# A change to a kernel

A Trainium2 kernel in raw Bass. Each change is traced through the code before it is run; then its result is given, and at the end why.

## The inputs

From the reference program:

~~~python
D_MODEL = 1024
BATCH = 1
SEQ = 512
DEPTH = 1
ROPE_THETA = 10000.0
NORM_EPS = 1e-6
GN_EPS = 1e-5
RET_HEADS = 4
RET_DK = 64
RET_DV = 128
RET_CHUNK = 128
NSA_HEADS = 8
NSA_KV_HEADS = 2
NSA_DK = 64
NSA_GROUP = NSA_HEADS // NSA_KV_HEADS
CMP_BLOCK = 32
CMP_STRIDE = 16
CMP_HID = 256
SLC_BLOCK = 64
SLC_TOPK = 16
SLC_LOCAL = 2
WINDOW = 512
NSA_QBLOCK = 128
SEL_BIG = 1e9
NEG = -1e30
D_RET = RET_HEADS * RET_DV
D_NSA = NSA_HEADS * NSA_DK
D_MIX = D_RET + D_NSA
RET_QK = RET_HEADS * RET_DK
NSA_KV = NSA_KV_HEADS * NSA_DK
NSA_GATES = 3 * NSA_HEADS
SPLITS = [RET_QK, RET_QK, D_RET, D_RET, D_NSA] + [NSA_KV] * 6 + [NSA_GATES]
IN_COLS = sum(SPLITS)
D_FF = 2816
CONV_WIDTH = 3
MIX_WIDTH = D_MODEL
HGRN_WIDTH = MIX_WIDTH // 2
CONV_WIDTH_2 = MIX_WIDTH - HGRN_WIDTH
HGRN_HEAD_DIM = 128
HGRN_HEADS = HGRN_WIDTH // HGRN_HEAD_DIM
CONV_GROUPS = 4
CONV_GROUP_DIM = CONV_WIDTH_2 // CONV_GROUPS
CONV_TAPS = 3
CHUNK = 64
IN_COLS_2 = 4 * HGRN_WIDTH + 3 * CONV_WIDTH_2
def setup_inputs(seed=0):
    out = dict(first_inputs(seed))
    for name, value in second_inputs(seed + 1).items():
        if name != "x":
            out[name + "_2"] = value
    return out
def setup_inputs(seed=0):
    import zlib
    import numpy as np
    out = dict(_drawn_inputs(seed))
    spreads = {}
    factors = {'ret_gn_w': 2.928,
     'cmp_k_pos': 44.85,
     'cmp_v_pos': 4.394,
     'norm_ffn_post': 3.514,
     'norm1_w_2': 6.204,
     'hgrn_onorm_w_2': 25.125,
     'conv_onorm_w_2': 64.0,
     'norm2_w_2': 22.139,
     'final_norm_w_2': 7.759}
    for name, (base, spread) in spreads.items():
        noise = np.random.default_rng([zlib.crc32(name.encode()), seed]).standard_normal(out[name].shape)
        drawn = base * np.exp(spread * noise) if base else spread * noise
        out[name] = __import__('jax').numpy.asarray(drawn.astype(out[name].dtype))
    for name, factor in factors.items():
        out[name] = (out[name] * factor).astype(out[name].dtype)
    return out
~~~

## The kernel

This version passes the check below. Parts that the changes do not touch are left out, as marked.

~~~python
from contextlib import ExitStack
import numpy as np
import concourse.bass as bass
from concourse import mybir
F32 = mybir.dt.float32
F32R = mybir.dt.float32r
U32 = mybir.dt.uint32
I32 = mybir.dt.int32
ACT = mybir.ActivationFunctionType
ALU = mybir.AluOpType
AX = mybir.AxisListType.X
P = 128
D = 1024
S = 512
NT = S // P
# ... lines 16 to 24 left out
DK = 64
# ... lines 26 to 30 left out
GROUP = 8
NGRP = P // GROUP
PH, PK, TOPK = 8, 128, 16
PHASES = [("win", 24), ("cmp", 8), ("ada", 6 * NK), ("wout", 8), ("up", 2 * NF), ("down", NF),
          ("win2", 28), ("wout2", 8), ("query", 16), ("experts", 2 * P)]
FIRST = {}
# ... lines 37 to 41 left out
def constants():
# ... lines 43 to 64 left out
    cols["iota"] = np.tile(i.astype(f), (P, 1))
# ... lines 66 to 86 left out
def build(nc, d):
    const_at, n_const = offsets(CONST_COLS)
    param_at, n_param = offsets(PARAM_COLS)
    with ExitStack() as ctx:
# ... lines 91 to 97 left out
        def sem(name):
            if name not in sems:
                sems[name] = ctx.enter_context(nc.semaphore(name))
            return sems[name]
        CON, PAR = sb("CON", n_const), sb("PAR", n_param)
        X = sb("X", NT * D)[:, :].rearrange("p (t n) -> p t n", t=NT)
# ... lines 104 to 106 left out
        RAW = sb("RAW", RING * CW)[:, :].rearrange("p (r n) -> p r n", r=RING)
# ... lines 108 to 113 left out
        A = sb("A", 22528)
        PS = ctx.enter_context(nc.psum_tensor("PS", [P, 8, 512], F32))
        def con(name):
            o, w = const_at[name]
            return CON[:, o:o + w]
# ... lines 119 to 122 left out
        def misc(n):
            used_misc[0] += n
            assert used_misc[0] <= 1024
            return MISC[:, used_misc[0] - n:used_misc[0]]
        ident = con("ident")
        sumsq, rstd = misc(4), misc(4)
        def wait(eng, s, v):
            if not (isinstance(v, int) and v <= 0):
                eng.wait_ge(sem(s), v)
        phase = {"pe": 0, "act": 0, "dve": 0}
        def barrier(eng, who):
            phase[who] += 1
            eng.drain().then_inc(sem("phase_ended"), 1)
            eng.wait_ge(sem("phase_ended"), 3 * phase[who])
        def link_for(eng, name):
            count = [0]
            def link(ins):
                count[0] += 1
                ins.then_inc(sem(name), 1)
                eng.wait_ge(sem(name), count[0])
            return link
# ... lines 144 to 153 left out
        def split_high(act, c, w=CW):
# ... lines 155 to 157 left out
            wait(act, "chunk_used", number(c, 1 - RING))
            nc.scalar.activation(WHr[:, slot(c), 0:w], RAW[:, slot(c), 0:w], ACT.Copy).then_inc(sem("high_done"), 1)
        def split_low(dve, c, w=CW):
# ... lines 161 to 163 left out
            nc.vector.tensor_tensor(WLr[:, slot(c), 0:w], RAW[:, slot(c), 0:w], WH[:, slot(c), 0:w],
                                    ALU.subtract).then_inc(sem("low_done"), 1)
# ... lines 166 to 188 left out
        def mm_n1(pe, c, L, first, final):
            pe.wait_ge(sem("low_done"), number(c, 1))
            for t in range(NT):
                ts = slice(t * P, (t + 1) * P)
                for h in range(2):
                    hs = slice(h * 512, (h + 1) * 512)
# ... lines 195 to 198 left out
        JUNK = A[:, 4096:5120]
        TMP = A[:, 5120:6144].rearrange("p (r n) -> p r n", r=2)
# ... lines 201 to 203 left out
        def rms_act(act, link, src, tag, n=NT):
            for t in range(n):
                ins = nc.scalar.activation(JUNK if len(src(t).shape) == 2 else JUNK.rearrange("p (a b) -> p a b", a=2),
# ... lines 207 to 209 left out
            ins.then_inc(sem("rms_squares"), 1)
            act.wait_ge(sem("rms_mean"), NORMS.index(tag) + 1)
            nc.scalar.activation(rstd, rstd, ACT.Sqrt).then_inc(sem("rms_root"), 1)
        def rms_dve(dve, link, tag):
            dve.wait_ge(sem("rms_squares"), NORMS.index(tag) + 1)
            nc.vector.tensor_scalar(rstd, sumsq, 1.0 / D, EPS, ALU.mult, ALU.add).then_inc(sem("rms_mean"), 1)
# ... lines 216 to 224 left out
        def turn_dve(dve, link, tag, scale, bias=None, ready=None):
            for k in range(NK):
                n = NK * TURNS.index(tag) + k
                dve.wait_ge(sem("tile_turned"), n + 1)
                wait(dve, "tile_high", n - 1)
                sc = scale(k)
                if sc is None:
                    ins = nc.vector.tensor_copy(TMP[:, k % 2, :], PS[:, k, :])
                elif bias is None:
                    ins = nc.vector.tensor_scalar(TMP[:, k % 2, :], PS[:, k, :], sc, None, ALU.mult)
                else:
                    ins = nc.vector.tensor_scalar(TMP[:, k % 2, :], PS[:, k, :], sc, bias(k), ALU.mult, ALU.add)
                ins.then_inc(sem("tile_scaled"), 1)
                dve.wait_ge(sem("tile_high"), n + 1)
                link(nc.vector.tensor_tensor(HLr[:, k, :], TMP[:, k % 2, :], HH[:, k, :], ALU.subtract))
        def turn_act(act, tag):
            for k in range(NK):
                act.wait_ge(sem("tile_scaled"), NK * TURNS.index(tag) + k + 1)
                nc.scalar.activation(HHr[:, k, :], TMP[:, k % 2, :], ACT.Copy).then_inc(sem("tile_high"), 1)
        def norm_turn(eng, who, tag, link=None, scale=None, bias=None):
# ... lines 245 to 258 left out
        def add_normed(eng, who, tag, link=None):
# ... lines 260 to 272 left out
        PJ = A[:, 0:NT * IN_COLS].rearrange("p (t n) -> p t n", t=NT)
# ... lines 274 to 278 left out
        RT = R1.rearrange("p (k t) -> p k t", k=8)
        QT = R2.rearrange("p (k t) -> p k t", k=8)
        KT = A[:, o2:o2 + 2048].rearrange("p (k t) -> p k t", k=4)
# ... lines 282 to 288 left out
        def rope_dve(link):
            for t in range(NT):
                for o, n in ((RQ, 8), (NQ, 8), (KSL, 2), (KWN, 2)):
                    src = PJ[:, t, o:o + n * DK].rearrange("p (h x) -> p h x", x=DK)
# ... lines 293 to 318 left out
        CT = PJ[:, 0, RQ:RQ + 512], PJ[:, 1, RQ:RQ + 512]
# ... lines 320 to 322 left out
        gates = misc(NT * 24).rearrange("p (t g h) -> p t g h", t=NT, g=3)
# ... lines 324 to 326 left out
        nmax, zsum = misc(64), misc(64)
        units = [(b, t, h) for b in range(2) for t in range(NT) for h in range(NH)]
        GT = A[:, 0:NF * S].rearrange("p (k t) -> p k t", k=NF)
        CV = A[:, NF * S:NF * S + 2048].rearrange("p (r t) -> p r t", r=4)
        GSHr = over("A", "GSH", NF * S + 2048, 2048, F32R).rearrange("p (r t) -> p r t", r=4)
        GSLr = over("A", "GSL", NF * S + 4096, 2048, F32R).rearrange("p (r t) -> p r t", r=4)
        GSH = GSHr.bitcast(F32)
        CA = misc(8)
        CABr = over("HH", "CAB", 2048, 2048, F32R).rearrange("p (s k n) -> p s k n", s=2, k=NK)
        CAB = CABr.bitcast(F32)
        MOD = misc(32)
        MASKr = over("A", "MASK", o3 + 4640, 2 * P, F32R).rearrange("p (s n) -> p s n", s=2)
# ... lines 339 to 343 left out
        def reg(n, k=4):
            return A[:, n * 2048:(n + 1) * 2048].rearrange("p (k t) -> p k t", k=k)
        HQ, HF, HG, HV, CB, CC, CX = (reg(n) for n in range(7))
        HK, SC8, SC9 = reg(7), reg(8), reg(9)
        RST = A[:, 20992:22528]
        LEVEL = RST[:, 0:1024].bitcast(U32).rearrange("p (n t) -> p n t", n=8)
        STATE = RST.rearrange("p (c h n) -> p c h n", c=3, h=4)
        lb, oml, lbt = misc(4), misc(4), misc(12)
        eb = misc(16)
# ... lines 353 to 375 stand in the diff
        GE = A[:, 18432:19456].rearrange("p (r t) -> p r t", r=2)
        WF = A[:, 19456:20480].rearrange("p (r t) -> p r t", r=2)
        YA = X
        ffc = par("ffconv").rearrange("p (m w) -> p m w", w=3)
        def flat(r):
            return r.rearrange("p k t -> p (k t)")
        def experts(eng, step):
            cx = FIRST["experts"]
            step((cx, 0, 0), 0, 0, True, False)
            with eng.Fori(0, (NGRP - 2) // 2) as i:
# ... lines 386 to 391 left out
        dr = d
        @block.sync
        def _(sp):
            def load(c, src, w=CW):
                v = number(c, 1 - RING)
                wait(sp, "low_done", v)
                dst = RAW[:, slot(c), 0:w]
                if len(src.shape) == 3:
                    dst = dst.rearrange("p (a b) -> p a b", a=src.shape[1])
                sp.dma_start(dst, src).then_inc(sem(f"raw_landed{slot(c)}"), 16)
            win = dr["w_in"].rearrange("(q k p) n -> q p k n", q=4, p=P)
# ... lines 403 to 430 left out
            def step(c, g8, b, u, v):
                n = 0
                g = g8 // GROUP if isinstance(g8, int) else group_of(c)
                for half in range(2):
                    if u:
                        for m in range(4 * half, 4 * half + 4):
                            load(plus(c, n), dr["peer_u"][g8 + m])
# ... lines 438 to 446 left out
        def _(pool):
            xt = dr["x"].rearrange("(t p) n -> p t n", p=P)
            pool.dma_start(X, xt).then_inc(sem("x_landed"), 16)
            pool.dma_start(CON[:, :], dr["const"]).then_inc(sem("const_landed"), 16)
            pool.dma_start(PAR[:, :], dr["param"]).then_inc(sem("param_landed"), 16)
            pool.dma_start(ROW[:, :], dr["nm_post"].partition_broadcast(P)).then_inc(sem("row_landed"), 16)
            for g in range(2):
                pool.dma_start(GATE[:, g, :], dr["bada_gate"][g].partition_broadcast(P)).then_inc(sem("gb_landed"), 16)
            pool.wait_ge(sem("phase_ended"), 3 * 2)
            pool.dma_start(DEC, dr["decay"].rearrange("p (h x) -> p h x", h=RH)).then_inc(sem("decay_landed"), 16)
            pool.wait_ge(sem("phase_ended"), 3 * 4)
            pool.dma_start(W2, dr["cmp_w2"].rearrange("w (f p) n -> p w f n", p=P)).then_inc(sem("w2_landed"), 16)
            pool.dma_start(POS, dr["cmp_pos"]).then_inc(sem("w2_landed"), 16)
            pool.wait_ge(sem("phase_ended"), 3 * 10)
            pool.dma_start(ROW[:, :], dr["nf_post"].partition_broadcast(P)).then_inc(sem("row_landed"), 16)
            pool.wait_ge(sem("phase_ended"), 3 * 14)
            pool.dma_start(ROW[:, :], dr["final_w"].partition_broadcast(P)).then_inc(sem("row_landed"), 16)
            pool.dma_start(RST[:, 0:1024], dr["levels"].bitcast(F32)).then_inc(sem("levels_landed"), 16)
# ... lines 465 to 477 stand in the diff
            for n in range(LEAD):
                split_high(act, (n, 0, 0))
            act.wait_ge(sem("const_landed"), 16)
            act.wait_ge(sem("param_landed"), 16)
            act.wait_ge(sem("x_landed"), 16)
            norm_turn(act, "act", "pre1", link)
            for b in range(6):
# ... lines 485 to 489 left out
                for t in range(NT):
                    last = nc.scalar.activation(PJ[:, t, b * 512:b * 512 + w], PS[:, 4 * (b % 2) + t, 0:w], ACT.Copy)
# ... lines 492 to 496 left out
            for n in range(20):
                act.wait_ge(sem("head_turned"), n + 1)
                dst = RT[0:64, n, :] if n < 8 else QT[0:64, n - 8, :] if n < 16 else KT[0:64, n - 16, :]
                nc.scalar.activation(dst, PS[0:64, n % 8, :], ACT.Copy,
# ... lines 501 to 505 left out
            for w in range(2):
# ... lines 507 to 511 left out
                nc.scalar.activation(BLHr, BLK, ACT.Copy).then_inc(sem("blk_high"), 1)
# ... lines 513 to 515 left out
                for f in range(2):
                    for g in range(2):
                        src = PS[:, 2 + f, 32 * g:32 * g + 32]
# ... lines 519 to 531 left out
            nc.scalar.activation(E4, E4, ACT.Exp).then_inc(sem("cmp_exp"), 1)
# ... lines 533 to 537 left out
            for s in range(len(units) + 1):
                if s < len(units):
# ... lines 540 to 542 left out
                    wait(act, "at_turned", s - 1)
# ... lines 544 to 546 left out
                if u >= 0 and u % 2 == 0:
                    w = (units[u][1] + 1) * P
                    act.wait_ge(sem("at_turned"), u + 1)
                    wait(act, "at_pv", u - 1)
                    nc.scalar.activation(PT[:, u % 2, 0:w], PS[:, 2 + u % 2, 0:w], ACT.Copy).then_inc(sem("at_stored0"), 1)
# ... lines 552 to 554 left out
                elif v in (0, 1, 3, 4) and k == NK:
                    act.wait_ge(sem("chunk_used"), FIRST["ada"] + NK * (v + 1))
                    wait(act, "mod_taken", v)
# ... lines 558 to 580 left out
            for k in range(NF):
                if k == 0:
                    for m in range(3):
                        nc.scalar.activation(GSHr[:, m, :], GT[:, m, :], ACT.Copy).then_inc(sem("gt_high"), 1)
# ... lines 585 to 592 left out
            nc.scalar.activation(lbt[:, 4:12], lbt[:, 4:12], ACT.Exp).then_inc(sem("lb_exp"), 1)
            norm_turn(act, "act", "pre3", link)
            c0 = FIRST["win2"]
            for m in range(24):
                split_high(act, (c0 + m + LEAD, 0, 0))
                kind, n = m // 4, m % 4
                act.wait_ge(sem("chunk_used"), c0 + m + 1)
                src = PS[:, m % 4, :]
                if kind == 0:
                    ins = nc.scalar.activation(HQ[:, n, :], src, ACT.Copy)
                elif kind == 1:
                    nc.scalar.activation(HF[:, n, :], src, ACT.Sigmoid)
                    ins = nc.scalar.activation(HK[:, n, :], src, ACT.Sigmoid, scale=-1.0)
                elif kind == 2:
                    ins = nc.scalar.activation(HG[:, n, :], src, ACT.Silu)
                else:
                    ins = nc.scalar.activation((CB, CC, CX)[kind - 3][:, n, :], src, ACT.Copy)
                ins.then_inc(sem("p2_stored"), 1)
# ... lines 611 to 623 left out
            for n, m in enumerate(LEVELS):
# ... lines 625 to 627 left out
                nc.scalar.activation(e[:, :, 1, :], e[:, :, 1, :], ACT.Exp).then_inc(sem("lv_exp"), 1)
            barrier(act, "act")
            nc.scalar.activation(CC, CX, ACT.Exp)
            nc.scalar.activation(eb, flat(CX)[:, 127::128], ACT.Exp)
            act.wait_ge(sem("dk_diff"), 1)
            nc.scalar.activation(SC9, SC9, ACT.Exp).then_inc(sem("dk_exp"), 1)
            act.wait_ge(sem("kd_turned"), 1)
            for h in range(4):
                last = nc.scalar.activation(SC8[:, h, 0:384], PS[:, 4 + h, 0:384], ACT.Copy)
# ... lines 637 to 642 left out
            nc.scalar.activation(HHr[:, 0:4, :], SC8, ACT.Copy)
            nc.scalar.activation(HHr[:, 4:8, :], CB, ACT.Copy).then_inc(sem("y2_high"), 1)
# ... lines 645 to 650 left out
            for m in range(17):
                if m < 16:
                    split_high(act, (c0 + m + LEAD, 0, 0))
                    act.wait_ge(sem("chunk_used"), c0 + m + 1)
                    wait(act, "keys_scored", m - 1)
                    nc.scalar.activation(QE[:, m % 2, :], PS[:, m % 4, :], ACT.Copy).then_inc(sem("query_stored"), 1)
                if m >= 1:
                    n = m - 1
                    act.wait_ge(sem("keys_scored"), n + 1)
# ... lines 660 to 694 stand in the diff
                n = 0
                for half in range(2):
                    if u:
                        for m in range(4 * half, 4 * half + 4):
                            split_high(act, plus(c, n + LEAD))
                            act.wait_ge(sem("chunk_used"), number(c, n + 1))
# ... lines 701 to 712 left out
            rms_act(act, link, lambda t: X[:, t, :], "final")
        @block.vector
        def _(dve):
            link = link_for(dve, "dve_step")
# ... lines 717 to 729 left out
            for u in range(4 * RH):
# ... lines 731 to 733 left out
                if j == 0:
                    wait(dve, "rt_out", h - 1)
# ... lines 736 to 747 left out
            nc.vector.tensor_scalar(var, var, GN_EPS, None, ALU.add).then_inc(sem("gn_var"), 1)
# ... lines 749 to 759 left out
            for w in range(2):
                o = (KCM, VCM)[w]
                for t in range(NT):
                    src = PJ[:, t, o:o + 128].rearrange("p (g x) -> p g x", g=2).unsqueeze(2).to_broadcast([P, 2, 2, 64])
# ... lines 764 to 767 left out
                for jj in range(2):
                    for g in range(2):
                        ps = slice(64 * jj, 64 * jj + 64)
                        for half in range(2):
                            src = CT[g][ps, :].rearrange("p (n k j) -> p k n j", k=8, j=2)[:, :, half:half + 31, jj]
# ... lines 773 to 777 left out
                nc.vector.tensor_tensor(BLLr, BLK, BLH, ALU.subtract).then_inc(sem("blk_low"), 1)
                for q in range(4):
                    split_low(dve, (FIRST["cmp"] + 4 * w + q + LEAD, 0, 0))
                if w == 0:
                    dve.wait_ge(sem("kc_ready"), 1)
                    src = PS[0:64, 4, 0:64]
# ... lines 784 to 832 left out
            for s in range(len(units) + 2):
# ... lines 834 to 840 left out
                if 0 <= u < len(units) and u % 2 == 1:
                    w = (units[u][1] + 1) * P
                    dve.wait_ge(sem("at_turned"), u + 1)
                    wait(dve, "at_pv", u - 1)
# ... lines 845 to 849 left out
                elif v < 6 and k == NK and v % 3 == 2:
# ... lines 851 to 853 left out
                    nc.vector.tensor_tensor(g2, g2, PS[:, 6:8, :], ALU.add).then_inc(sem("mod_taken"), 1)
# ... lines 855 to 887 left out
            with dve.Fori(0, NF // 2) as i:
                for j in range(4):
                    split_low(dve, (cu + j + LEAD, i, 4))
                    dve.wait_ge(sem("up_tap"), i * 4 + (j + 1))
                    nc.vector.scalar_tensor_tensor(CV[:, j, 1:], PS[:, j, 0:S - 1], ffc[:, i * 4 + j, 1:2], CV[:, j, 1:],
                                                   ALU.mult, ALU.add).then_inc(sem("up_mid"), 1)
                    dve.wait_ge(sem("up_mid"), i * 4 + (j + 1))
                    nc.vector.scalar_tensor_tensor(CV[:, j, 2:], PS[:, j, 0:S - 2], ffc[:, i * 4 + j, 0:1], CV[:, j, 2:],
                                                   ALU.mult, ALU.add).then_inc(sem("up_conv"), 1)
# ... lines 897 to 919 left out
            nc.vector.tensor_tensor(lbt[:, 8:12], l1, lbt[:, 0:4], ALU.subtract).then_inc(sem("lb_shifted"), 1)
# ... lines 921 to 944 left out
            nc.vector.tensor_scalar(CC, PS[:, 0:4, :], 1.0 / P, EPS, ALU.mult, ALU.add).then_inc(sem("cv_mean"), 1)
# ... lines 946 to 970 left out
            for n, m in enumerate(LEVELS):
# ... lines 972 to 977 left out
                wait(dve, "lv_scores", 4 * n)
# ... lines 979 to 987 left out
            nc.vector.tensor_tensor(flat(SC9).rearrange("p (b x) -> p b x", x=P), b[:, :, P - 1:P].to_broadcast([P, 16, P]), b,
                                    ALU.subtract).then_inc(sem("dk_diff"), 1)
# ... lines 990 to 993 left out
            for c in range(3):
                dve.wait_ge(sem("kv_ready"), c + 1)
                for h in range(4):
# ... lines 997 to 999 left out
                    else:
                        last = nc.vector.scalar_tensor_tensor(STATE[:, c, h, :], STATE[:, c - 1, h, :],
                                                              eb[:, 4 * h + c:4 * h + c + 1], ps, ALU.mult, ALU.add)
# ... lines 1003 to 1005 left out
            nc.vector.tensor_scalar(SC9, PS[:, 4:8, :], 1.0 / P, EPS, ALU.mult, ALU.add).then_inc(sem("o_mean"), 1)
            dve.wait_ge(sem("o_root"), 1)
            link(nc.vector.reciprocal(SC9, SC9))
# ... lines 1009 to 1014 left out
            nc.vector.tensor_tensor(HLr[:, 0:4, :], SC8, HH[:, 0:4, :], ALU.subtract)
            nc.vector.tensor_tensor(HLr[:, 4:8, :], CB, HH[:, 4:8, :], ALU.subtract)
# ... lines 1017 to 1020 left out
            for t in range(NT):
                x2 = XN[:, t, :].rearrange("p (a b) -> p a b", a=2)
                link(nc.vector.tensor_tensor(x2, banks(t), GATE[:, 0, :].rearrange("p (a b) -> p a b", a=2), ALU.mult))
                nc.vector.tensor_tensor(X[:, t, :], X[:, t, :], XN[:, t, :], ALU.add)
            barrier(dve, "dve")
            norm_turn(dve, "dve", "pre4", link, lambda k: MOD[:, 24 + k:25 + k], lambda k: MOD[:, 16 + k:17 + k])
            TI = TIU.bitcast(U32)
            c0 = FIRST["query"]
            def best16(vals, idx, src, work):
                link(nc.vector.max(vals[:, 0:8], src))
                nc.vector.max_index(idx[:, 0:8], vals[:, 0:8], src)
# ... lines 1032 to 1037 stand in the diff
                    dve.wait_ge(sem("scores_stored"), m)
                    for t in range(NT):
                        best16(TV[:, t, m - 1, :], TI[:, t, m - 1, :], SS[:, t, m - 1, :], WORK[:, 0:PK])
            dve.wait_ge(sem("scores_stored"), 16)
            for t in range(NT):
# ... lines 1043 to 1094 stand in the diff
            dve.wait_ge(sem("acc_done"), 1)
            nc.vector.memset(WF[:, 0, 0:1], 0.0).then_inc(sem("w_done"), 2)
            def step(c, g8, b, u, v):
                n = 0
                for half in range(2):
                    if u:
                        for m in range(4 * half, 4 * half + 4):
                            split_low(dve, plus(c, n + LEAD))
                            dve.wait_ge(sem("gelu_done"), g8 + (m + 5))
                            dve.wait_ge(sem(f"gates_landed{m % 4}"), (g8 * 4 + 16) if m < 4 else (g8 * 4 + 32))
                            dve.wait_ge(sem("w_done"), g8 + (m + 2))
                            nc.vector.tensor_tensor(WF[:, m % 2, :], GE[:, m % 2, :], GR_[:, m % 4, :], ALU.mult)\
                                .then_inc(sem("w_done"), 1)
                            dve.wait_ge(sem("w_high"), g8 + (m + 1))
                            nc.vector.tensor_tensor(WGTr[:, b, 1, m, :], WF[:, m % 2, :], WGT[:, b, 0, m, :],
                                                    ALU.subtract).then_inc(sem("w_low"), 1)
                            n += 1
                    if v:
# ... lines 1113 to 1116 left out
                        for t in range(NT):
                            acc = YA[:, t, half * 512:(half + 1) * 512]
                            last = nc.vector.tensor_tensor(acc, acc, PS[:, t, :], ALU.add)
# ... lines 1120 to 1133 left out
        def _(pe):
            pe.wait_ge(sem("const_landed"), 16)
            norm_turn(pe, "pe", "pre1")
            for b in range(6):
                w = 512 if b < 5 else TAIL
                wait(pe, "proj_stored", b - 1)
# ... lines 1140 to 1143 left out
            for n in range(20):
                wait(pe, "head_stored", n - 7)
# ... lines 1146 to 1158 left out
            for h in range(RH):
                for j in range(NT):
                    u = 4 * h + j
                    wait(pe, "rt_decayed", u - 3)
                    nc.tensor.matmul(PS[:, u % 4, 0:S - j * P], RT[0:64, 4 + h, j * P:(j + 1) * P],
                                     RT[0:64, h, j * P:S], start=True, stop=True).then_inc(sem("rt_scores"), 1)
# ... lines 1165 to 1168 left out
            for w in range(2):
# ... lines 1170 to 1190 left out
                if w == 0:
# ... lines 1192 to 1196 left out
                    nc.tensor.transpose(PS[0:64, 5, 0:64], KC[0:64, 0, :], ident[0:64, 0:64]).then_inc(sem("kct_ready"), 1)
# ... lines 1198 to 1225 left out
            for s in range(len(units) + 2):
                if s < len(units):
                    b, t, h = units[s]
                    wait(pe, "at_exp", s - 1)
# ... lines 1230 to 1234 left out
                if v < 6 and k < NK:
                    if k == 0:
                        wait(pe, "mod_taken", v)
                    c = (FIRST["ada"] + NK * v + k, 0, 0)
                    pe.wait_ge(sem("low_done"), number(c, 1))
                    for half in range(2):
                        hs = slice(half * 512, (half + 1) * 512)
# ... lines 1242 to 1261 left out
                if u >= 0:
# ... lines 1263 to 1265 left out
                    if h == 0:
                        wait(pe, "at_taken", n - 1)
# ... lines 1268 to 1292 left out
            for m in range(24):
                wait(pe, "p2_stored", m - 3)
# ... lines 1295 to 1303 left out
            for n in range(8):
# ... lines 1305 to 1307 left out
                for h in range(4):
                    wait(pe, "lv_taken", 4 * (n - 2) + h + 1)
# ... lines 1310 to 1327 left out
            for c in range(4):
                wait(pe, "state_ready", c)
                cs = slice(c * P, (c + 1) * P)
# ... lines 1331 to 1336 left out
            for h in range(4):
                last = nc.tensor.matmul(PS[:, 4 + h, :], con("ones"), SC9[:, h, :], start=True, stop=True)
# ... lines 1339 to 1346 left out
            for m in range(17):
                if m < 16:
                    wait(pe, "query_stored", m - 3)
                    mm_t(pe, (c0 + m, 0, 0), PS[:, m % 4, :])
                if m >= 1:
                    n = m - 1
                    pe.wait_ge(sem("query_stored"), n + 1)
                    wait(pe, "scores_stored", n - 3)
                    for t in range(NT):
                        last = nc.tensor.matmul(PS[:, 4 + n % 4, t * P:(t + 1) * P], QE[:, n % 2, t * P:(t + 1) * P],
# ... lines 1357 to 1377 stand in the diff
            def step(c, g8, b, u, v):
                n = 0
                for half in range(2):
                    if u:
                        for m in range(4 * half, 4 * half + 4):
                            pe.wait_ge(sem("gelu_done"), g8 + (m + 1))
                            mm_t(pe, plus(c, n), PS[:, 4 + m % 4, :])
                            n += 1
                    if v:
                        pe.wait_ge(sem("acc_done"), (g8 // 4 + (half - 1)) if isinstance(g8, int)
                                   else (acc_of(c) + half))
                        for q in range(4):
# ... lines 1390 to 1392 left out
                            for r in range(2):
                                i2 = 2 * q + r
                                for t in range(NT):
                                    ts = slice(t * P, (t + 1) * P)
                                    rs = slice(r * 512, (r + 1) * 512)
# ... lines 1398 to 1401 left out
            def acc_of(c):
                s_ = (c[0] - FIRST["experts"] - GROUP) // (2 * GROUP)
                return c[1] * 4 + (2 * s_ + 1)
            experts(pe, step)
            barrier(pe, "pe")
def kernel(**inputs):
# ... lines 1408 to 1445 left out
        "query": columns(v["peer_w_query_2"][0]),
        "subk": v["peer_sub_keys_2"][0].reshape(16, PK, P).transpose(2, 0, 1),
        "peer_u": v["peer_u_2"][0].reshape(P, P, NK, P).transpose(1, 3, 2, 0).reshape(P, P, 1024),
        "peer_v": v["peer_v_2"][0],
    }
    arrays = {k: np.ascontiguousarray(a) for k, a in arrays.items()}
# ... lines 1452 to 1458 stand in the diff
    r = run_bass_kernel_spmd(nc, [{"in_" + k: a for k, a in arrays.items()}], core_ids=[0])
    return r.results[0]["out_0"].reshape(1, S, D)
~~~

## The check

Each version is built for the chip and then run in the instruction-level simulator with its race detector on. The run must end, and the outputs must be finite and agree with the reference within bounds. A version can fail by a data race, a semaphore race, a deadlock, NaN or inf, wrong values, a read of memory that it has not written, or a refusal by the build. The simulator fills memory that was never written with NaN and refuses most reads of bytes that still belong to an earlier tile.

## Change 1, to the kernel above

~~~diff
--- before.py
+++ after.py
@@ -353,23 +353,23 @@
         SS = A[:, 0:8192].rearrange("p (t f n) -> p t f n", t=NT, f=16)
         SUBK = A[:, 8192:10240].rearrange("p (f n) -> p f n", f=16)
         QE = A[:, 10240:11264].rearrange("p (r t) -> p r t", r=2)
-        TV = A[:, 16384:17408].rearrange("p (t f k) -> p t f k", t=NT, f=16)
-        TIU = A[:, 17408:18432].rearrange("p (t f k) -> p t f k", t=NT, f=16)
-        BV = A[:, 18432:18944].rearrange("p (u k) -> p u k", u=32)
-        BI = A[:, 18944:19456].rearrange("p (u k) -> p u k", u=32)
-        LST = A[:, 20992:22528].rearrange("p (l t) -> p l t", l=3)
-        WORK = A[:, 19456:19712]
-        CAND = A[:, 19712:19968]
-        CAND2 = A[:, 19968:20224]
-        PA = A[:, 8192:8704]
-        PB = A[:, 8704:9216]
-        TF = A[:, 9216:10240].rearrange("p (t f k) -> p t f k", t=NT, f=16)
-        EQ = A[:, 10240:12288].rearrange("p (h k a) -> p h k a", h=PH, k=TOPK)
-        N1 = A[:, 12288:12800].rearrange("p (t u) -> p t u", t=NT)
-        N2 = A[:, 12800:13312].rearrange("p (t u) -> p t u", t=NT)
-        zg = misc(32)
-        STG = A[:, 0:16384].rearrange("p (i t) -> p i t", i=P)
-        OH = A[:, 16384:16384 + 4096].rearrange("p (r s n) -> p r s n", r=16, s=2)
+        XF = X.rearrange("p t n -> p (t n)")
+        TV = XF[:, 0:1024].rearrange("p (t f k) -> p t f k", t=NT, f=16)
+        TIU = XF[:, 1024:2048].rearrange("p (t f k) -> p t f k", t=NT, f=16)
+        BV = XF[:, 2048:2304].rearrange("p (r h k) -> p r h k", r=2, h=PH)
+        BI = XF[:, 2304:2432].rearrange("p (h k) -> p h k", h=PH)
+        CAND, CAND2 = XF[:, 2432:2688], XF[:, 2688:2944]
+        PAB = XF[:, 2944:3200].rearrange("p (s u) -> p s u", s=2)
+        N12 = XF[:, 3200:3712].rearrange("p (r s u) -> p r s u", r=2, s=2)
+        TF = XF[:, 3712:3968].rearrange("p (f k) -> p f k", f=16)
+        WORK = XF[:, 3968:4096]
+        EQ = A[:, 20480:21504].rearrange("p (h k a) -> p h k a", h=PH // 2, k=TOPK)
+        LST = A[:, 21504:22272].rearrange("p (r l t) -> p r l t", r=2, l=3)
+        zg = misc(8)
+        HALF = 64
+        STG = A[:, 0:16384].rearrange("p (r i t) -> p r i t", r=2, i=P)
+        OHA = A[:, 16384:18432].rearrange("p (r n) -> p r n", r=16)
+        OHB = A[:, 18432:20480].rearrange("p (r n) -> p r n", r=16)
         WGTr = over("A", "WGT", 0, 16384, F32R).rearrange("p (b s i t) -> p b s i t", b=2, s=2, i=GROUP)
         WGT = WGTr.bitcast(F32)
         GR_ = A[:, 16384:18432].rearrange("p (r t) -> p r t", r=4)
@@ -465,13 +465,44 @@
             pool.wait_ge(sem("phase_ended"), 3 * 20)
             pool.dma_start(dr["x3"], X).then_inc(sem("x3_saved"), 16)
             pool.dma_start(SUBK, dr["subk"]).then_inc(sem("subkeys_landed"), 16)
-            pool.wait_ge(sem("phase_ended"), 3 * 25)
+            link = link_for(pool, "pool_step")
+            def numbers(t, n):
+                wait(pool, "eq_summed", 4 * t + n)
+                hs = slice(4 * (n % 2), 4 * (n % 2) + 4)
+                p3 = PAB[:, n // 2, :].rearrange("p (h k) -> p h k", h=PH)[:, hs].unsqueeze(3)
+                it = con("iota")[:, 0:TOPK].unsqueeze(1).unsqueeze(1)
+                link(nc.gpsimd.tensor_tensor(EQ, p3.to_broadcast([P, PH // 2, TOPK, TOPK]),
+                                             it.to_broadcast([P, PH // 2, TOPK, TOPK]), ALU.subtract))
+                link(nc.gpsimd.tensor_scalar(EQ, EQ, 0.0, None, ALU.is_equal))
+                num = TF[:, n // 2::2, :][:, hs].unsqueeze(2).to_broadcast([P, PH // 2, TOPK, TOPK])
+                nc.gpsimd.tensor_tensor(EQ, EQ, num, ALU.mult).then_inc(sem("eq_ready"), 1)
+            for s_ in range(NT + 2):
+                if s_ < NT:
+                    pool.wait_ge(sem("places_ready"), s_ + 1)
+                    numbers(s_, 0)
+                t = s_ - 2
+                if t >= 0:
+                    pool.wait_ge(sem("list_stored"), t + 1)
+                    with pool.Fori(0, 8) as i:
+                        for r in range(2):
+                            pool.wait_ge(sem("gm_ready"), i * 4 + (32 * t + 2 * r + 2))
+                            rows = OHA[:, 8 * r:8 * r + 8, :]
+                            nums = LST[:, t % 2, 0, bass.ds(i * 16 + 8 * r, 8)].unsqueeze(2).to_broadcast([P, 8, P])
+                            nc.gpsimd.tensor_tensor(rows, con("iota").unsqueeze(1).to_broadcast([P, 8, P]), nums,
+                                                    ALU.subtract).then_inc(sem("rows_apart"), 1)
+                            pool.wait_ge(sem("rows_apart"), i * 2 + (16 * t + r + 1))
+                            nc.gpsimd.tensor_scalar(rows, rows, 0.0, None, ALU.is_equal).then_inc(sem("rows_ready"), 1)
+                if s_ < NT:
+                    for n in range(1, 4):
+                        numbers(s_, n)
+            pool.wait_ge(sem("phase_ended"), 3 * 24)
             pool.dma_start(XN, dr["x3"]).then_inc(sem("x3_back"), 16)
             pool.wait_ge(sem("x3_back"), 16)
             pool.wait_ge(sem("out_ready"), NT)
             pool.dma_start(dr["out"].rearrange("(t p) n -> p t n", p=P), X).then_inc(sem("out_landed"), 16)
             pool.wait_ge(sem("out_landed"), 16)
-            pool.wait_ge(sem("gates_written"), 16 * NT)
+            for r in range(2):
+                pool.wait_ge(sem(f"gates_written{r}"), 16 * NT)
         @block.scalar
         def _(act):
             link = link_for(act, "act_step")
@@ -660,35 +691,42 @@
                     nc.scalar.activation(SS[:, :, n, :], PS[:, 4 + n % 4, :].rearrange("p (t n) -> p t n", t=NT),
                                          ACT.Copy).then_inc(sem("scores_stored"), 1)
             barrier(act, "act")
-            act.wait_ge(sem("best_shifted"), 1)
-            nc.scalar.activation(BV, BV, ACT.Exp).then_inc(sem("best_exp"), 1)
-            for n in range(3):
-                act.wait_ge(sem("list_turned"), n + 1)
-                nc.scalar.activation(LST[:, n, :], PS[:, n, :], ACT.Copy)
-            barrier(act, "act")
             act.sem_inc(sem("gm_stored"), 4)
-            for t in range(NT):
-                wait(act, "gates_written", 16 * t)
-                with act.Fori(0, 8) as i:
-                    for q in range(4):
-                        act.wait_ge(sem("gm_ready"), i * 4 + (32 * t + q + 5))
-                        dst = STG.rearrange("p i t -> p t i")[:, bass.ds(i * 16 + 4 * q, 4), :]
-                        nc.scalar.activation(dst, PS[:, q, :].rearrange("p (t n) -> p t n", t=4), ACT.Copy)\
-                            .then_inc(sem("gm_stored"), 1)
-                act.wait_ge(sem("gm_stored"), 32 * (t + 1) + 4)
-                act.dma_start(dr["gate_matrices"][:, :, t * P:(t + 1) * P], STG).then_inc(sem("gates_written"), 16)
+            gm = dr["gate_matrices"]
+            for s_ in range(NT + 2):
+                if s_ < NT:
+                    act.wait_ge(sem("best_shifted"), s_ + 1)
+                    nc.scalar.activation(BV[:, s_ % 2], BV[:, s_ % 2], ACT.Exp).then_inc(sem("best_exp"), 1)
+                if 1 <= s_ <= NT:
+                    act.wait_ge(sem("list_turned"), s_)
+                    nc.scalar.activation(LST[:, (s_ - 1) % 2], PS[:, 4, 0:3 * P].rearrange("p (l t) -> p l t", l=3), ACT.Copy)\
+                        .then_inc(sem("list_stored"), 1)
+                for u in (2 * s_ - 4, 2 * s_ - 3):
+                    if u < 0:
+                        continue
+                    wait(act, f"gates_written{u % 2}", 16 * (u // 2))
+                    with act.Fori(0, 4) as i:
+                        for q in range(4):
+                            act.wait_ge(sem("gm_ready"), i * 4 + (16 * u + q + 5))
+                            dst = STG[:, u % 2].rearrange("p i t -> p t i")[:, bass.ds(i * 16 + 4 * q, 4), :]
+                            nc.scalar.activation(dst, PS[:, q, :].rearrange("p (t n) -> p t n", t=4), ACT.Copy)\
+                                .then_inc(sem("gm_stored"), 1)
+                    act.wait_ge(sem("gm_stored"), 16 * (u + 1) + 4)
+                    act.dma_start(gm[u], STG[:, u % 2]).then_inc(sem(f"gates_written{u % 2}"), 16)
             barrier(act, "act")
             cx = FIRST["experts"]
             nc.scalar.preload_act_table(ACT.Gelu)
             act.sem_inc(sem("gelu_done"), 4)
             def load_gates(e, m):
-                act.dma_start(GR_[:, m % 4, :], dr["gate_matrices"][:, e, :]).then_inc(sem(f"gates_landed{m % 4}"), 16)
+                act.dma_start(GR_[:, m % 4, :].rearrange("p (u t) -> p u t", t=HALF),
+                              gm.rearrange("u p i t -> i p u t")[e]).then_inc(sem(f"gates_landed{m % 4}"), 16)
             def high(e, m, b):
                 act.wait_ge(sem("w_done"), e + 3)
                 nc.scalar.activation(WGTr[:, b, 0, m, :], WF[:, m % 2, :], ACT.Copy).then_inc(sem("w_high"), 1)
                 if not (isinstance(e, int) and e + 4 >= P):
                     load_gates(e + 4, m)
-            act.wait_ge(sem("gates_written"), 16 * NT)
+            for r in range(2):
+                act.wait_ge(sem(f"gates_written{r}"), 16 * NT)
             for m in range(4):
                 load_gates(m, m)
             def step(c, g8, b, u, v):
@@ -1032,6 +1070,7 @@
                 link(nc.vector.match_replace(work, vals[:, 0:8], src, -3.0e38))
                 link(nc.vector.max(vals[:, 8:16], work))
                 link(nc.vector.max_index(idx[:, 8:16], vals[:, 8:16], work))
+            dve.wait_ge(sem("x3_saved"), 16)
             for m in range(16):
                 split_low(dve, (c0 + m + LEAD, 0, 0))
                 if m >= 1:
@@ -1043,52 +1082,53 @@
                 best16(TV[:, t, 15, :], TI[:, t, 15, :], SS[:, t, 15, :], WORK[:, 0:PK])
             barrier(dve, "dve")
             BIu = BI.bitcast(U32)
-            for u in range(32):
-                t, h = u // 8, u % 8
+            PABu = PAB.bitcast(U32)
+            def pairs(t, h):
                 cand = CAND.rearrange("p (a b) -> p a b", a=TOPK)
                 link(nc.vector.tensor_tensor(cand, TV[:, t, 2 * h, :].unsqueeze(2).to_broadcast([P, TOPK, TOPK]),
                                              TV[:, t, 2 * h + 1, :].unsqueeze(1).to_broadcast([P, TOPK, TOPK]), ALU.add))
-                best16(BV[:, u, :], BIu[:, u, :], CAND, CAND2)
-            link(nc.vector.tensor_copy(zg, BV[:, :, 0]))
-            nc.vector.tensor_tensor(BV, BV, zg.unsqueeze(2).to_broadcast([P, 32, TOPK]), ALU.subtract)\
-                .then_inc(sem("best_shifted"), 1)
-            bi = BIu.rearrange("p u k -> p (u k)")
-            link(nc.vector.tensor_scalar(PA.bitcast(U32), bi, 4, None, ALU.logical_shift_right))
-            link(nc.vector.tensor_scalar(PB.bitcast(U32), bi, 15, None, ALU.bitwise_and))
-            link(nc.vector.tensor_copy(PA, PA.bitcast(U32)))
-            link(nc.vector.tensor_copy(PB, PB.bitcast(U32)))
-            link(nc.vector.tensor_copy(TF, TI))
-            for side, (pos, out) in enumerate(((PA, N1), (PB, N2))):
-                for t in range(NT):
-                    p3 = pos[:, t * P:(t + 1) * P].rearrange("p (h k) -> p h k", h=PH).unsqueeze(3)
-                    it = con("iota")[:, 0:TOPK].unsqueeze(1).unsqueeze(1)
-                    link(nc.vector.tensor_tensor(EQ, p3.to_broadcast([P, PH, TOPK, TOPK]),
-                                                 it.to_broadcast([P, PH, TOPK, TOPK]), ALU.is_equal))
-                    num = TF[:, t, side::2, :].unsqueeze(2).to_broadcast([P, PH, TOPK, TOPK])
-                    link(nc.vector.tensor_tensor(EQ, EQ, num, ALU.mult))
-                    last = nc.vector.tensor_reduce(out[:, t, :], EQ.rearrange("p h k a -> p (h k) a"), AX, ALU.add)
-                    if t < NT - 1:
-                        link(last)
-                last.then_inc(sem("list_ready"), 1)
-                dve.wait_ge(sem("list_ready"), side + 1)
-            dve.wait_ge(sem("best_exp"), 1)
-            link(nc.vector.tensor_reduce(zg, BV, AX, ALU.add))
-            link(nc.vector.reciprocal(zg, zg))
-            nc.vector.tensor_tensor(BV, BV, zg.unsqueeze(2).to_broadcast([P, 32, TOPK]), ALU.mult)\
-                .then_inc(sem("list_ready"), 1)
+                best16(BV[:, t % 2, h, :], BIu[:, h, :], CAND, CAND2)
+            def summed(t, n):
+                dve.wait_ge(sem("eq_ready"), 4 * t + n + 1)
+                nc.vector.tensor_reduce(N12[:, t % 2, n // 2, (n % 2) * 64:(n % 2) * 64 + 64],
+                                        EQ.rearrange("p h k a -> p (h k) a"), AX, ALU.add).then_inc(sem("eq_summed"), 1)
+            for s_ in range(NT + 2):
+                if s_ < NT:
+                    wait(dve, "list_turned", s_ - 1)
+                    for h in range(PH):
+                        pairs(s_, h)
+                        if s_ >= 1 and h % 2 == 1:
+                            summed(s_ - 1, h // 2)
+                    link(nc.vector.tensor_copy(zg, BV[:, s_ % 2, :, 0]))
+                    nc.vector.tensor_tensor(BV[:, s_ % 2], BV[:, s_ % 2], zg.unsqueeze(2).to_broadcast([P, PH, TOPK]),
+                                            ALU.subtract).then_inc(sem("best_shifted"), 1)
+                    bi = BIu.rearrange("p h k -> p (h k)")
+                    nc.vector.tensor_scalar(PABu[:, 0], bi, 4, None, ALU.logical_shift_right)
+                    link(nc.vector.tensor_scalar(PABu[:, 1], bi, 15, None, ALU.bitwise_and))
+                    nc.vector.tensor_copy(TF, TI[:, s_])
+                    nc.vector.tensor_copy(PAB, PABu).then_inc(sem("places_ready"), 1)
+                elif s_ == NT:
+                    for n in range(4):
+                        summed(s_ - 1, n)
+                if 1 <= s_ <= NT:
+                    t = s_ - 1
+                    dve.wait_ge(sem("best_exp"), t + 1)
+                    link(nc.vector.tensor_reduce(zg, BV[:, t % 2], AX, ALU.add))
+                    link(nc.vector.reciprocal(zg, zg))
+                    nc.vector.tensor_tensor(BV[:, t % 2], BV[:, t % 2], zg.unsqueeze(2).to_broadcast([P, PH, TOPK]),
+                                            ALU.mult).then_inc(sem("list_ready"), 1)
+                t = s_ - 2
+                if t >= 0:
+                    dve.wait_ge(sem("list_stored"), t + 1)
+                    with dve.Fori(0, 8) as i:
+                        for j in range(16):
+                            if j % 4 == 0:
+                                dve.wait_ge(sem("gm_ready"), i * 4 + (32 * t + j // 4 + 1))
+                            tok = i * 16 + j
+                            ins = nc.vector.tensor_scalar(OHB[:, j, :], con("iota"), LST[:, t % 2, 1, bass.ds(tok, 1)],
+                                                          LST[:, t % 2, 2, bass.ds(tok, 1)], ALU.is_equal, ALU.mult)
+                            ins.then_inc(sem("onehot_ready"), 1)
             barrier(dve, "dve")
-            for t in range(NT):
-                with dve.Fori(0, 8) as i:
-                    for j in range(16):
-                        if j % 4 == 0:
-                            dve.wait_ge(sem("gm_ready"), i * 4 + (32 * t + j // 4 + 1))
-                        tok = i * 16 + (t * P + j)
-                        nc.vector.tensor_scalar(OH[:, j, 0, :], con("iota"), LST[:, 0, bass.ds(tok, 1)], None, ALU.is_equal)
-                        nc.vector.tensor_scalar(OH[:, j, 1, :], con("iota"), LST[:, 1, bass.ds(tok, 1)],
-                                                LST[:, 2, bass.ds(tok, 1)], ALU.is_equal, ALU.mult)\
-                            .then_inc(sem("onehot_ready"), 1)
-            barrier(dve, "dve")
-            dve.wait_ge(sem("x3_saved"), 16)
             for t in range(NT):
                 nc.vector.memset(YA[:, t, :], 0.0)
             dve.drain().then_inc(sem("acc_done"), 1)
@@ -1357,21 +1397,26 @@
                                                 SUBK[:, n, :], start=True, stop=True)
                     last.then_inc(sem("keys_scored"), 1)
             barrier(pe, "pe")
-            for n in range(3):
-                pe.wait_ge(sem("list_ready"), n + 1)
-                src = (N1, N2, BV.rearrange("p (t h) k -> p t (h k)", t=NT))[n]
-                for t in range(NT):
-                    last = nc.tensor.transpose(PS[:, n, t * P:(t + 1) * P], src[:, t, :], ident)
-                last.then_inc(sem("list_turned"), 1)
-            barrier(pe, "pe")
             pe.sem_inc(sem("gm_ready"), 4)
-            for t in range(NT):
+            for s_ in range(1, NT + 2):
+                if s_ <= NT:
+                    t = s_ - 1
+                    pe.wait_ge(sem("list_ready"), t + 1)
+                    wait(pe, "list_stored", t)
+                    for n, src in enumerate((N12[:, t % 2, 0], N12[:, t % 2, 1], BV[:, t % 2].rearrange("p h k -> p (h k)"))):
+                        last = nc.tensor.transpose(PS[:, 4, n * P:(n + 1) * P], src, ident)
+                    last.then_inc(sem("list_turned"), 1)
+                t = s_ - 2
+                if t < 0:
+                    continue
                 with pe.Fori(0, 8) as i:
                     for q in range(4):
                         pe.wait_ge(sem("gm_stored"), i * 4 + (32 * t + q + 1))
+                        if q % 2 == 0:
+                            pe.wait_ge(sem("rows_ready"), i * 2 + (16 * t + q // 2 + 1))
                         for j in range(4 * q, 4 * q + 4):
                             pe.wait_ge(sem("onehot_ready"), i * 16 + (P * t + j + 1))
-                            last = nc.tensor.matmul(PS[:, q, (j % 4) * P:(j % 4 + 1) * P], OH[:, j, 0, :], OH[:, j, 1, :],
+                            last = nc.tensor.matmul(PS[:, q, (j % 4) * P:(j % 4 + 1) * P], OHA[:, j, :], OHB[:, j, :],
                                                     start=True, stop=True)
                         last.then_inc(sem("gm_ready"), 1)
             barrier(pe, "pe")
@@ -1452,7 +1497,7 @@
     d = {}
     for name, a in arrays.items():
         d[name] = nc.dram_tensor("in_" + name, a.shape, mybir.dt.from_np(a.dtype), kind="ExternalInput").ap()
-    d["gate_matrices"] = nc.dram_tensor("gate_matrices", (P, P, S), F32, kind="Internal").ap()
+    d["gate_matrices"] = nc.dram_tensor("gate_matrices", (S // 64, P, P, 64), F32, kind="Internal").ap()
     d["x3"] = nc.dram_tensor("x3", (P, NT, D), F32, kind="Internal").ap()
     d["out"] = nc.dram_tensor("out_0", (S, D), F32, kind="ExternalOutput").ap()
     build(nc, d)
~~~

### Trace

1. The hunks, in order.
- Buffers: `TV`, `TIU`, `BV`, `BI`, `CAND`, `CAND2`, `PAB`, `N12`, `TF`, `WORK` move into `X` (`XF`); `EQ`, `LST`, `STG` (two halves), `OHA`, `OHB` are laid out anew in `A`; `zg` shrinks to 8.
- Pool: new `numbers` and a one-hot loop; semaphores `pool_step`, `eq_summed`, `eq_ready`, `places_ready`, `list_stored`, `gm_ready`, `rows_apart`, `rows_ready`; phase wait 25 becomes 24.
- ScalarE: one barrier removed; step loop `s_`; bank 4 copied to `LST`; `gates_written0/1`; new `load_gates` pattern.
- VectorE: `x3_saved` wait moved up; `pairs`, `summed`; one barrier removed.
- TensorE: one barrier removed; transposes into bank 4; `rows_ready` wait.
- Host: `gate_matrices` becomes (8, 128, 128, 64).

2. Layout. `XF` ranges run 0 to 4096 without overlap. In `A`: `STG` 0:16384, `OHA` to 18432, `OHB` to 20480, `EQ` to 21504 (4·16·16 = 1024), `LST` to 22272 (2·3·128 = 768), inside 22528. `STG` overlaps `SS`, `SUBK`, `QE`, but is first written after the barrier that ends the query phase. `best16(..., CAND, CAND2)` keeps a 256-wide work area.

3. Does scratch in `X` destroy the residual? The save `pool.dma_start(dr["x3"], X)` follows phase 20, and `dve.wait_ge(sem("x3_saved"), 16)` now precedes the first `best16`. The bodies of `norm_turn` are left out; whether the save follows the last write of `X` is unchanged by the diff. The `memset(YA...)` follows the barrier after the new loop, and every pool and TensorE read of `XF` is waited on through `eq_ready` or precedes that barrier.

4. Barriers. Each of the three engines loses exactly one, and the pool's `3 * 25` becomes `3 * 24`. The counts agree.

5. Legality. The pool touches only SBUF (`EQ`, `PAB`, `TF`, `OHA`, `LST`, `CON`). Its ops are `subtract`, `mult` and a `tensor_scalar` `is_equal` on fp32; whether broadcast 4-D patterns or a register slice are refused on GpSimd, the Trainium skill does not say. `load_gates` moves 128 partitions × 8 runs of 256 bytes, contiguous in the last dim; `gm[u]` holds [p, i, t] and is read as [e][p, u, t], token 64u + t, matching `u = 2t, 2t+1`.

6. Deadlock through `places_ready`? VectorE step 0: eight `pairs`, `places_ready` = 1. Pool step 0: `numbers(0,0)` waits `eq_summed` ≥ 0 (skipped), then n = 1 needs `eq_summed` ≥ 1. VectorE step 1 runs `summed(0, 0..3)` at h = 1, 3, 5, 7, each waiting `eq_ready` ≥ n+1. The ping-pong closes, and `EQ` is guarded both ways. `PAB` and `TF` are rewritten only after `summed(s_-1, 3)` saw `eq_ready` = 4s_, so the pool's reads are complete.

7. Deadlock at step 2? VectorE waits `list_turned` ≥ 1: TensorE step 1 needs `list_ready` ≥ 1, given at the end of VectorE step 1 after `best_exp` ≥ 1. Pool step 1 supplies `numbers(1, ·)` during VectorE step 2. Pool step 2 needs `places_ready` ≥ 3, given before VectorE's one-hot loop; `numbers(2,0)` needs `eq_summed` ≥ 8, reached. Pool's row loop, t = 0, i = 0: r = 0 needs `gm_ready` ≥ 2, r = 1 ≥ 4. The +4 is issued only as TensorE leaves the barrier, before its loop, so both hold. TensorE step 2 transposes after `list_ready` ≥ 2 and `list_stored` ≥ 1, then loops. ScalarE step 2 needs `best_shifted` ≥ 3 and `list_turned` ≥ 2, both ahead of the loops. Step 3: `numbers(2, 1..3)` come after the pool's loop for t = 0 and meet VectorE's step 3. At step 4 VectorE sums tile 3 (`eq_ready` 13 to 16); the pool issued n = 0 to 3 in its step 3. No cycle appears.

8. `OHA` reuse. At i = 1, r = 0 waits `gm_ready` ≥ 6 = 4 + 2: groups q = 0, 1 of i = 0 (rows 0 to 7) are done. r = 1 waits 8. Last trip t = 3, i = 7, r = 1: 28 + 96 + 4 = 128, groups up to 124 done, the previous trip. TensorE waits `rows_ready` ≥ 2i + 16t + q//2 + 1, final value 64. Consistent.

9. `LST` slot reuse. ScalarE step 3 writes slot 0 after `list_turned` ≥ 3; TensorE issues that transpose after its t = 0 loop, which waited all `onehot_ready` and `rows_ready` of tile 0. Bank 4 is rewritten only after `list_stored` ≥ t. `BV` slot reuse is covered by `wait(dve, "list_turned", s_ - 1)`; `N12` slot (s_-1)%2 was last read for tile s_-3, covered too. At step 4 `summed(3, n)` writes slot 1, read for tile 1 (`list_turned` 2), already seen at step 3.

10. `STG` halves. u waits `gates_written{u%2}` ≥ 16·(u//2); one DMA per semaphore is in flight; the totals are 64 = 16·NT. `gm_stored` ≥ 16(u+1) + 4 precedes each store.

11. Is `N12` complete when TensorE reads it? It waits `list_ready`, carried by the `BV` multiply; VectorE never waits on `eq_summed`. Between the last `summed` and that multiply stand linked ops on `dve_step`, which VectorE waited on. Ordering rests on a later instruction's completion implying an earlier one's on a strict FIFO queue, as the Trainium skill's "PSUM — Partial Sum Buffer" states for VectorE queues. The same holds for `TF` before `places_ready` and `PABu[:, 0]` before its linked neighbour.

12. Neighbours on VectorE around `zg`. At step s_ < NT: `link(tensor_copy(zg, ...))`, then the subtract reads `zg` with only `best_shifted`, which VectorE does not wait on directly. The next write, `tensor_reduce(zg, ...)`, follows a linked `bitwise_and` op, so it is covered. After the multiply reads `zg` at step 1 (`list_ready`), step 2 waits `list_turned` ≥ 1, which follows it. At step 4 there is no such wait: step 3's multiply reads `zg`, then the one-hot loop for t = 1, four `summed`, then `tensor_reduce(zg, ...)`. VectorE waits `eq_ready` ≥ 14, which the pool gave after `eq_summed` ≥ 13, a later VectorE instruction. That closes it.

13. `BIu` and `TF`. `tensor_scalar` reads `bi` after the last linked `max_index`. At step s_+1 `max_index` rewrites `BIu` after linked ops. `tensor_copy(PAB, PABu)` reads after the link. `pairs` rewrites `CAND` after a linked final `max_index`. The unlinked `summed` touches other bytes.

14. Pool neighbours. In the row loop, the subtract rewrites `rows` after `gm_ready`, which follows `rows_ready` through TensorE; `is_equal` waits `rows_apart`. `numbers` links its first two ops. The pool's waits `gm_ready` ≥ 2 and ≥ 4 are met by the single `sem_inc` of 4, as VectorE's existing ≥ 1 to 4 are; one increment meets each, in TensorE's order.

15. Values. `TF[:, n // 2::2, :][:, hs]` picks side n//2, heads 4(n%2) onward, written to `N12` columns 64(n%2) onward: order (h k), as `BV`. Small integers subtract exactly, so `is_equal` to 0 matches the old compare. `best_exp` ≥ t+1 guards the right slot.

16. Weighing. No certain fault is found. The riskiest new access is the reuse of `X` as scratch, closed by `dve.wait_ge(sem("x3_saved"), 16)`, then the `N12` read of step 11. Remaining risk lies in a refusal of the GpSimd operands or a same-engine race report. The forecast is a pass.

Verdict before the run: it passes the check (chance of passing: 62 in 100).

### Result

The version passed the check.

## Why change 1 passed

A near version deadlocked:

~~~text
DeadlockException: Deadlock detected!
simulate(): machine quiescent with 14 timeline(s) still parked — deadlock:
  Core 0: PE waits for PL, PL waits for DVE, DVE waits for PE.
  The program has branches, so an instruction said to be still to come may never run.
  Core 0: PE is stuck at I-13055 (EventSemaphore, just before kernel.py:1412): rows_ready (Sem122) is 0 and must be >= 1. PL I-915 (TensorScalarPtr, kernel.py:490) would add 1, but comes 13 instructions after I-887, where PL is stuck; 63 more instructions would add to i
~~~

From that version to this one (the hunks that bear on the fault; one other is left out):

~~~diff
--- before.py
+++ after.py
@@ -467,27 +467,33 @@
             pool.dma_start(SUBK, dr["subk"]).then_inc(sem("subkeys_landed"), 16)
             link = link_for(pool, "pool_step")
+            def numbers(t, n):
+                wait(pool, "eq_summed", 4 * t + n)
+                hs = slice(4 * (n % 2), 4 * (n % 2) + 4)
+                p3 = PAB[:, n // 2, :].rearrange("p (h k) -> p h k", h=PH)[:, hs].unsqueeze(3)
+                it = con("iota")[:, 0:TOPK].unsqueeze(1).unsqueeze(1)
+                link(nc.gpsimd.tensor_tensor(EQ, p3.to_broadcast([P, PH // 2, TOPK, TOPK]),
+                                             it.to_broadcast([P, PH // 2, TOPK, TOPK]), ALU.subtract))
+                link(nc.gpsimd.tensor_scalar(EQ, EQ, 0.0, None, ALU.is_equal))
+                num = TF[:, n // 2::2, :][:, hs].unsqueeze(2).to_broadcast([P, PH // 2, TOPK, TOPK])
+                nc.gpsimd.tensor_tensor(EQ, EQ, num, ALU.mult).then_inc(sem("eq_ready"), 1)
             for s_ in range(NT + 2):
                 if s_ < NT:
                     pool.wait_ge(sem("places_ready"), s_ + 1)
-                    for side in range(2):
-                        for hh in range(2):
-                            hs = slice(4 * hh, 4 * hh + 4)
-                            wait(pool, "eq_summed", 4 * s_ + 2 * side + hh)
-                            p3 = PAB[:, side, :].rearrange("p (h k) -> p h k", h=PH)[:, hs].unsqueeze(3)
-                            it = con("iota")[:, 0:TOPK].unsqueeze(1).unsqueeze(1)
-                            link(nc.gpsimd.tensor_tensor(EQ, p3.to_broadcast([P, PH // 2, TOPK, TOPK]),
-                                                         it.to_broadcast([P, PH // 2, TOPK, TOPK]), ALU.subtract))
-                            link(nc.gpsimd.tensor_scalar(EQ, EQ, 0.0, None, ALU.is_equal))
-                            num = TF[:, side::2, :][:, hs].unsqueeze(2).to_broadcast([P, PH // 2, TOPK, TOPK])
-                            nc.gpsimd.tensor_tensor(EQ, EQ, num, ALU.mult).then_inc(sem("eq_ready"), 1)
+                    numbers(s_, 0)
                 t = s_ - 2
                 if t >= 0:
                     pool.wait_ge(sem("list_stored"), t + 1)
                     with pool.Fori(0, 8) as i:
-                        for j in range(16):
-                            if j % 4 == 0:
-                                pool.wait_ge(sem("gm_ready"), i * 4 + (32 * t + j // 4 + 1))
-                            nc.gpsimd.tensor_scalar(OHA[:, j, :], con("iota"), LST[:, t % 2, 0, bass.ds(i * 16 + j, 1)],
-                                                    None, ALU.is_equal).then_inc(sem("rows_ready"), 1)
+                        for r in range(2):
+                            pool.wait_ge(sem("gm_ready"), i * 4 + (32 * t + 2 * r + 2))
+                            rows = OHA[:, 8 * r:8 * r + 8, :]
+                            nums = LST[:, t % 2, 0, bass.ds(i * 16 + 8 * r, 8)].unsqueeze(2).to_broadcast([P, 8, P])
+                            nc.gpsimd.tensor_tensor(rows, con("iota").unsqueeze(1).to_broadcast([P, 8, P]), nums,
+                                                    ALU.subtract).then_inc(sem("rows_apart"), 1)
+                            pool.wait_ge(sem("rows_apart"), i * 2 + (16 * t + r + 1))
+                            nc.gpsimd.tensor_scalar(rows, rows, 0.0, None, ALU.is_equal).then_inc(sem("rows_ready"), 1)
+                if s_ < NT:
+                    for n in range(1, 4):
+                        numbers(s_, n)
             pool.wait_ge(sem("phase_ended"), 3 * 24)
             pool.dma_start(XN, dr["x3"]).then_inc(sem("x3_back"), 16)
~~~

The place most open to failure is the order of the pool's work inside one step. `EQ` is a single buffer, so `numbers(s_, n)` for n ≥ 1 waits `eq_summed` ≥ 4·s_ + n, and VectorE runs `summed(s_, ·)` only in step s_+1, after its step-s_ one-hot loop, which waits on `gm_ready` from TensorE.

In the near version the pool issued all four parts before the row loop. At s_ = 2 the second part needs `eq_summed` ≥ 9, while VectorE has given 8. VectorE's loop for t = 0 needs `gm_ready` ≥ 5 at i = 1, and TensorE adds to it only after `rows_ready` ≥ 1. This matches "PE waits for PL, PL waits for DVE, DVE waits for PE" and "rows_ready (Sem122) is 0 and must be >= 1". The printed message does not name the semaphore of I-887; of the pool's waits on VectorE before the row loop, `places_ready` ≥ 3 and `eq_summed` ≥ 8 are already met, which leaves `eq_summed` ≥ 9.

This version issues only `numbers(s_, 0)` (needs 8, already reached) before the row loop, and puts `for n in range(1, 4): numbers(s_, n)` after it. The rule comes from the code and the message: each engine passes its waits in program order, so an increment placed behind a blocked wait cannot arrive. The pass is a simulator result; the chip is not run.

The trace in hindsight. Step 7 decided it: "`numbers(2, 1..3)` come after the pool's loop for t = 0", with `eq_summed` ≥ 8 reached for `numbers(2,0)`.

Step 14 is true but narrow: "The pool's waits `gm_ready` ≥ 2 and ≥ 4 are met by the single `sem_inc` of 4" holds only at t = 0, i = 0; at i = 1 they are 6 and 8, met by matmul increments, up to 128.

Steps 3 and 4 rested on left-out lines (`norm_turn`, the barrier total). The result settles, for the build and simulator only, the GpSimd operands of step 5 and the same-engine orderings of step 11.

To carry over. When a change software-pipelines several engines over a single shared buffer, run the first step in which all stages are active and check that no engine waits on an increment issued in a later step before it supplies what the current step's loop needs.
